# A change to a kernel

A Trainium2 kernel in raw Bass. Each change is traced through the code before it is run; then its result is given, and at the end why.

## The inputs

From the reference program:

~~~python
D_MODEL = 1024
BATCH = 1
SEQ = 512
DEPTH = 2
HEAD_DIM = 64
BLOCK = 128
EPS = 1e-6
NEG = -1e30
A_HEADS = 8
A_KV_HEADS = 2
IDX_HEADS = 8
IDX_DIM = 64
TOPK_MAX = 256
LRU_WIDTH = 512
LRU_BLOCKS = 8
CONV_WIDTH = 4
LRU_C = 8.0
C_HEADS = 8
Q_LORA = 256
KV_LORA = 128
QK_NOPE = 64
QK_ROPE = 32
V_DIM = 64
ROPE_THETA = 10000.0
D_HEADS = 8
D_KV_HEADS = 2
WINDOW = 128
N_BRANCH = 4
BRANCH_WIDTH = 512
N_ALIBI = A_HEADS + D_HEADS
D_FF = 2816
IN_SPLITS = (A_HEADS * HEAD_DIM, A_KV_HEADS * HEAD_DIM, A_KV_HEADS * HEAD_DIM,
             IDX_HEADS * IDX_DIM, IDX_DIM, IDX_HEADS,
             LRU_WIDTH, LRU_WIDTH,
             Q_LORA, KV_LORA + QK_ROPE,
             D_HEADS * HEAD_DIM, D_KV_HEADS * HEAD_DIM, D_KV_HEADS * HEAD_DIM,
             N_BRANCH * D_MODEL)
IN_WIDTH = sum(IN_SPLITS)
kernel_name = "hybrid_gated_dsa_rglru_mla_swa_macaron"
gather_rows = jax.vmap(lambda rows, idx: rows[idx])
~~~

The reference program's inputs, by name, type and shape:

~~~text
x: float32 [1, 512, 1024]
c: float32 [1, 1024]
w_ada: float32 [2, 1024, 9216]
b_ada: float32 [2, 9216]
norm_g: float32 [2, 6, 1024]
ffn1_w_in: float32 [2, 1024, 5632]
ffn1_w_out: float32 [2, 2816, 1024]
w_in: float32 [2, 1024, 7656]
conv_w: float32 [2, 4, 512]
conv_b: float32 [2, 512]
lru_wa: float32 [2, 8, 64, 64]
lru_ba: float32 [2, 512]
lru_wx: float32 [2, 8, 64, 64]
lru_bx: float32 [2, 512]
lru_lambda: float32 [2, 512]
mla_g_q: float32 [2, 256]
mla_g_kv: float32 [2, 128]
mla_w_uq: float32 [2, 256, 768]
mla_w_ukv: float32 [2, 128, 1024]
swa_sinks: float32 [2, 8]
w_branch: float32 [2, 4, 512, 1024]
w_out: float32 [2, 1024, 1024]
ffn2_w_in: float32 [2, 1024, 5632]
ffn2_w_out: float32 [2, 2816, 1024]
~~~

## The kernel

This version passes the check below. Parts that the changes do not touch are left out, as marked.

~~~python
from contextlib import ExitStack
import numpy as np
import concourse.bass as bass
from concourse import mybir
F32 = mybir.dt.float32
F32R = mybir.dt.float32r
ALU = mybir.AluOpType
ACT = mybir.ActivationFunctionType
AX_X = mybir.AxisListType.X
P = 128
DEPTH, D, T, FF = 2, 1024, 512, 2816
KD = D // P
TB = T // P
FT = FF // P
HEADS, HD = 8, 64
NOPE, ROPE = 64, 32
TOPK = min(256, T // 4)
NADA = 9
EPS = 1e-6
BIG = 1e30
A_SCALE = HD ** -0.5
C_SCALE = (NOPE + ROPE) ** -0.5
SLOPES = [2.0 ** (-8.0 * i / 16) for i in range(1, 17)]
SLOPE = {"D": SLOPES[:8], "A": SLOPES[8:]}
LRU_T = 512 // P
UNROLL = 4
RING, LEAD = 4, 3
# ... lines 28 to 33 left out
NPAR = _at
# ... lines 35 to 42 left out
S_SLOTS, PT_SLOTS = 4, 3
def mixer_schedule():
    def halves(units):
        for it in units:
# ... lines 47 to 49 left out
        queue = [(a, b, len(items), list(items)) for a, b, items in fills]
# ... lines 51 to 102 left out
MIXER = list(mixer_schedule())
# ... lines 104 to 109 left out
MIX_UNITS = [it for it in MIXER if it[0] in UNIT_KINDS]
# ... lines 111 to 118 left out
FFN_UNITS = 2 * FT + FT
U_FFN = (0, FFN_UNITS + len(MIX_UNITS))
U_MIX = FFN_UNITS
UNITS = 2 * FFN_UNITS + len(MIX_UNITS)
assert UNITS % RING == 0
# ... lines 124 to 130 stand in the diff
def ada_chunks(l, f):
    return ADA_FFN[f] - (2 if f == 1 and l == DEPTH - 1 else 0)
def ends(l, n):
    return l == DEPTH - 1 and n == 2
class Signal:
    def __init__(self, sem, per_layer, start=0):
# ... lines 137 to 143 stand in the diff
        def at(name, shape, dt, where):
            return nc.alloc_sbuf_tensor_at(name, shape, dt, offset=base + where)
        K = 1024
        x = at("x", [P, TB, D], F32, 0)
        hH = at("h_high", [P, KD, T], F32R, 16 * K)
        hL = at("h_low", [P, KD, T], F32R, 32 * K)
        raw = at("w_raw", [P, RING, 1024], F32, 48 * K)
        wH = at("w_high", [P, RING, 1024], F32R, 64 * K)
        wL = at("w_low", [P, RING, 1024], F32R, 80 * K)
        M0 = 96 * K
        fH = at("ffn_high", [P, FT, T], F32R, M0)
        fL = at("ffn_low", [P, FT, T], F32R, M0 + FT * 2 * K)
        Z0 = M0 + 88 * K
# ... lines 157 to 160 left out
        silu_c = at("silu_c", [P, D], F32, X0 + 8 * K)
# ... lines 162 to 174 stand in the diff
        hu = at("h_full", [P, 2, 2 * P], F32, X0 + 10 * K)
        yH = [at(f"y_high{i}", [P, 4, T], F32R, M0 + 16 * K * i) for i in range(2)]
# ... lines 177 to 224 left out
        ident = tiny("ident", P)
        ones = tiny("ones", P)
        parv = tiny("parv", NPAR + 1)
        mone = parv[:, NPAR:NPAR + 1]
        all_par = at("all_par", [P, DEPTH, NPAR], F32, C0 + marks["at"])
        marks["at"] += (4 * DEPTH * NPAR + 31) // 32 * 32
        mod = tiny("mod", NADA * KD)
        vecA = tiny("vec_scale", KD)
        vecC = tiny("vec_gate", KD)
        mod_sum = tiny("mod_sum", KD)
        ms = tiny("mean_sq", 8)
        rs = tiny("rstd_tok", 8)
        mhalf = tiny("minus_half", 8)
# ... lines 238 to 241 left out
        recip = tiny("recip", 8)
        skt = tiny("sink_tmp", 16)
        ssq0, ssq0e, ssq1, msy, rsy = (wi[:, TB * i:TB * (i + 1)] for i in range(5))
        sx = wi[:, 20:20 + 2 * TB]
        sxe, msx, rsx = wi[:, 28:28 + TB], rsum[:, 0:TB], rsum[:, TB:2 * TB]
# ... lines 247 to 251 left out
        bank = [ctx.enter_context(nc.psum_tensor(f"bank{i}", [P, T], F32)) for i in range(8)]
        def sig(name, per_layer, start=0):
            return Signal(ctx.enter_context(nc.semaphore(name)), per_layer, start)
        per_slot = UNITS // RING
        raw_full = [sig(f"raw_full{i}", 16 * per_slot) for i in range(RING)]
        hi_ready = [sig(f"hi_ready{i}", per_slot) for i in range(RING)]
        lo_ready = [sig(f"lo_ready{i}", per_slot, 1) for i in range(RING)]
        unit_done = [sig(f"unit_done{i}", per_slot, 1) for i in range(RING)]
        consts_in = sig("consts_in", 0)
        x_loaded = sig("x_loaded", 0)
        ada_full = [sig(f"ada_full{i}", 16 * NADA * 4) for i in range(2)]
        ada_used = sig("ada_used", 8 * NADA, 2)
        ada_start_in = [sig(f"ada_start_in{i}", 0) for i in range(ADA_GROUPS)]
        ada_free = sig("ada_free", 2)
        c_tanh = sig("c_tanh", 0)
        silu_ready = sig("silu_ready", 0)
        silu_saved = sig("silu_saved", 0)
        silu_in = sig("silu_in", C_IN)
# ... lines 270 to 274 left out
        NB = 3
        CN = 3
# ... lines 277 to 287 left out
        y_done = sig("y_done", (TB - 1) * NB)
        ssq1_ready = sig("ssq1_ready", TB * NB)
# ... lines 290 to 303 stand in the diff
        v_evicted = sig("v_evicted", V_USES, 2)
# ... lines 305 to 352 left out
        def split_high(eng, l, u, i=0):
            l, slot, n = use_of(l, u)
            eng.wait_ge(raw_full[slot].sem, raw_full[slot].at(l, 16 * (n + i + 1)))
            eng.wait_ge(unit_done[slot].sem, unit_done[slot].at(l, n + i))
            eng.activation(wH[:, slot], raw[:, slot], ACT.Copy).then_inc(hi_ready[slot].sem, 1)
        def split_low(eng, l, u, i=0):
            l, slot, n = use_of(l, u)
            eng.wait_ge(hi_ready[slot].sem, hi_ready[slot].at(l, n + i + 1))
            eng.tensor_tensor(wL[:, slot], raw[:, slot], wH[:, slot].bitcast(F32), ALU.subtract
                              ).then_inc(lo_ready[slot].sem, 1)
        def unit_ready(eng, l, u, i=0):
            l, slot, n = use_of(l, u)
            eng.wait_ge(lo_ready[slot].sem, lo_ready[slot].at(l, n + i + 1))
            return slot
# ... lines 367 to 369 left out
        def product(eng, o, slot, col, rows, rhs_h, rhs_l, first, last):
            a, b = wH[rows, slot, col:col + P], wL[rows, slot, col:col + P]
            eng.matmul(o, a, rhs_h, start=first, stop=False)
            eng.matmul(o, a, rhs_l, start=False, stop=False)
            return eng.matmul(o, b, rhs_h, start=False, stop=last)
        def token_product(eng, o, slot, kt, lhs_h, lhs_l, first, last):
            a, b = wH[:, slot, kt * T:(kt + 1) * T], wL[:, slot, kt * T:(kt + 1) * T]
            eng.matmul(o, lhs_h, a, start=first, stop=False)
# ... lines 378 to 385 stand in the diff
            else:
                wait_unit(eng, l, u_last)
        block = ctx.enter_context(nc.Block())
        @block.sync
# ... lines 390 to 407 stand in the diff
                    return
                sp.wait_ge(lo_ready[slot].sem, lo_ready[slot].at(ll, n + i))
                src = stream[bass.ds(l * UNITS + u + RING * i, 1)]
                sp.dma_start(raw[:, slot], src.rearrange("a p n -> p (a n)")).then_inc(raw_full[slot].sem, 16)
            def load_ada(s, src, l, n):
                sp.wait_ge(ada_used.sem, ada_used.at(l, n + s - 1))
                sp.dma_start(ada_raw[:, s % 2], src.rearrange("a b p n -> p (a b n)")).then_inc(
# ... lines 415 to 460 left out
        def _(pool):
# ... lines 462 to 490 stand in the diff
                        for pp in range(2):
                            pool.wait_ge(ffn_hi.sem, ffn_hi.at(l, f * FT + 2 * i + pp + 1))
                            m = bass.ds(2 * i + pp, 1)
                            pool.tensor_tensor(fL[:, m, :], act[:, pp:pp + 1, :], fH[:, m, :].bitcast(F32),
# ... lines 495 to 508 stand in the diff
            wait_unit(s, l, U_OF[it])
            s.activation(dst, bank_of(it)[:, :], ACT.Copy, scale=scale).then_inc(u_evicted.sem, 1)
        def merged_high(s, l, m0):
            for m in (m0, m0 + 1):
                s.wait_ge(merged_ready.sem, merged_ready.at(l, m + 1))
                s.activation(mH[:, m], merged[:, m], ACT.Copy).then_inc(mhi_ready.sem, 1)
# ... lines 515 to 683 left out
        def _(s):
            def gain_evict(l, n, b):
                s.wait_ge(gain_psum.sem, gain_psum.at(l, n + 1))
                s.activation(gain[:, 0:T], bank[b][:, :], ACT.Copy)
                s.activation(gain[:, T:D], bank[b + 1][:, :], ACT.Copy).then_inc(gain_ready.sem, 1)
            def squares_0(l, n, u):
                wait_unit(s, l, u)
                for tb in range(TB):
                    if tb > 1:
                        s.drain()
                    s.activation(junk[:, tb % 2], bank[4 + tb][:, :], ACT.Square, accum_out=ssq0[:, tb:tb + 1]
                                 ).then_inc(ssq0_ready.sem, 1)
# ... lines 696 to 741 stand in the diff
                        for pp in range(2):
# ... lines 743 to 745 left out
                            wait_unit(s, l, u0 + 2 * pp, i)
# ... lines 747 to 756 left out
                    if f == 0:
                        s.wait_ge(sp_in.sem, sp_in.at(l, 1))
                        s.activation(lt[1][:, :], lt[0][:, :], ACT.Exp, scale=-1.0).then_inc(sp_exp.sem, 1)
                    n = 2 * f
                    for q in range(FT - LEAD):
                        split_high(s, l, u0 + 2 * FT + q + LEAD)
                        if q == 3:
# ... lines 764 to 775 stand in the diff
        def lru_parameters(v, l):
            lam = parv[:, PAR["lam"]:PAR["lam"] + LRU_T]
# ... lines 778 to 956 left out
        def vector_attention(v, l, st):
# ... lines 958 to 985 left out
            if blk is not None:
# ... lines 987 to 989 left out
                v.tensor_tensor(yL[i][:, :, cols], bank[7][:, :].rearrange("p (t n) -> p t n", t=4),
                                yH[i][:, :, cols].bitcast(F32), ALU.subtract).then_inc(ylo_ready.sem, 1)
        @block.vector
        def _(v):
            def diagonal(dst, col):
                return v.tensor_tensor(dst, ident[:, None, :].broadcast_to([P, TB, P]),
                                       rs[:, col:col + TB][:, :, None].broadcast_to([P, TB, P]), ALU.mult)
# ... lines 997 to 1003 stand in the diff
                    if j >= 2:
# ... lines 1005 to 1011 left out
            def shift_col(which):
                c = SLOT_OF[[3, 6, 0][which]]
                return lambda j: mod[:, c * KD + j:c * KD + j + 1]
# ... lines 1015 to 1042 left out
            def mean_x(l, n, tb):
                c = slice(tb, tb + 1)
                v.wait_ge(sx_ready.sem, sx_ready.at(l, 2 * (TB * n + tb) + 2))
                v.tensor_scalar(sxe[:, c], sx[:, c], 1.0 / D, EPS, ALU.mult, ALU.add)
# ... lines 1047 to 1100 stand in the diff
                                       mod_sum[:, s:s + 1]).then_inc(ada_used.sem, 1)
            for slot in range(RING):
                v.sem_inc(lo_ready[slot].sem, 1)
            v.sem_inc(ada_used.sem, 2)
            v.sem_inc(pair_done.sem, 2)
# ... lines 1106 to 1135 stand in the diff
                    c0 = (ADA_OUT + 1) * f
# ... lines 1137 to 1178 left out
                    for q in range(FT - LEAD):
# ... lines 1180 to 1184 left out
                        if f == 0 and q < 8:
                            v.wait_ge(ada_full[q % 2].sem, ada_full[q % 2].at(l, 16 * (4 * ADA_OUT + q // 2 + 1)))
# ... lines 1187 to 1198 stand in the diff
            half = units // 2
            def step(q, kt, tb):
                a, j = q // half, q % half
                k = 2 * j + kt
                cols = slice(tb * P, (tb + 1) * P)
                return token_product(pe, bank[4 - 4 * a + tb][:, :], (u0 + q) % RING, kt, lhs_h[:, k, cols],
                                     lhs_l[:, k, cols], k == 0, k == units - 1)
            for q in range(units - RING):
# ... lines 1207 to 1215 left out
                mm.then_inc(unit_done[slot].sem, 1)
# ... lines 1217 to 1220 left out
            for tb in range(TB):
                for q in range(units - RING, units):
# ... lines 1223 to 1228 stand in the diff
                    mm.then_inc(y_done.sem, 1)
        def gain_spread(pe, l, n, b):
            pe.wait_ge(gain_in.sem, gain_in.at(l, n + 1))
            for i in range(2):
# ... lines 1233 to 1270 stand in the diff
                    it = it[1]
# ... lines 1272 to 1438 left out
        def tensor_values(pe, l, st):
# ... lines 1440 to 1446 left out
            for i in range(keys(g)[4]):
                for e in range(2):
# ... lines 1449 to 1451 left out
                    mm = pe.matmul(bank[7][HD * e:HD * e + HD, pair * P:(pair + 1) * P], vv,
                                   pt_sb[(g - 1 + e) % PT_SLOTS][:, i * P:(i + 1) * P], start=i == 0,
                                   stop=i == nk - 1)
            mm.then_inc(pv_done.sem, 1)
        @block.tensor
# ... lines 1457 to 1463 stand in the diff
                    def turn(i, units=range(4)):
                        for j in units:
# ... lines 1466 to 1468 left out
                            for k in range(KD):
                                mm = product(pe, bank[j][:, :], slot, k * P, slice(0, P), hH[:, k], hL[:, k], k == 0,
# ... lines 1471 to 1477 stand in the diff
                    def k_ready(k):
# ... lines 1479 to 1494 left out
    at = 0
# ... lines 1496 to 1517 left out
    for it in MIX_UNITS:
# ... lines 1519 to 1546 left out
    half = ROPE // 2
# ... lines 1548 to 1553 left out
    mixc = np.concatenate([dist, causal, (rope * np.float32(-C_SCALE)).astype(np.float32), rope, window], axis=1)
    return np.concatenate([np.eye(P), np.ones((P, P))], axis=1).astype(np.float32), mixc.astype(np.float32)
def kernel(**inputs):
# ... lines 1557 to 1564 left out
    stream = np.concatenate(parts, axis=0)
# ... lines 1566 to 1572 stand in the diff
        g, gn = _feature_major(a["norm_g"][l]), _feature_major(a["norm_g"][nxt[l]])
# ... lines 1574 to 1579 left out
    pars = np.stack(pars, axis=1)
    par0 = np.concatenate([_feature_major(a["b_ada"][0])[:, :2 * KD], _feature_major(a["norm_g"][0])[:, :KD]], axis=1)
    lruw = np.zeros((DEPTH, P, 2 * LRU_T, P), np.float32)
    for i, name in enumerate(("lru_wa", "lru_wx")):
        for n in range(8):
            rows = slice(64 * (n % 2), 64 * (n % 2) + 64)
            lruw[:, rows, LRU_T * i + n // 2, rows] = a[name][:, n]
# ... lines 1587 to 1592 stand in the diff
    arrays = {k: np.ascontiguousarray(v) for k, v in arrays.items()}
    nc = bacc.Bacc("TRN2", target_bir_lowering=False, num_devices=1)
    args = [nc.dram_tensor(k, v.shape, F32, kind="ExternalInput").ap() for k, v in arrays.items()]
    args.append(nc.dram_tensor("out", (P, TB, D), F32, kind="ExternalOutput").ap())
# ... lines 1597 to 1600 left out
~~~

## The check

Each version is built for the chip and then run in the instruction-level simulator with its race detector on. The run must end, and the outputs must be finite and agree with the reference within bounds. A version can fail by a data race, a semaphore race, a deadlock, NaN or inf, wrong values, a read of memory that it has not written, or a refusal by the build. The simulator fills memory that was never written with NaN and refuses most reads of bytes that still belong to an earlier tile.

## Change 1, to the kernel above

~~~diff
--- before.py
+++ after.py
@@ -124,7 +124,7 @@
 U_OF = {it: U_MIX + i for i, it in enumerate(MIX_UNITS)}
 ADA_FFN = (5, 3)
 ADA_OUT = ADA_FFN[0]
-ADA_GROUPS = 8
+ADA_GROUPS = KD
 ADA_ROWS = [[[], [0], [1], [2]], [[3], [4], [5, 6], [7]]]
 ADA_LOADS = [[[], [0, 1], [2], [3]], [[4], [5], [6], [7]]]
 C_IN = 32
@@ -137,7 +137,7 @@
         self.sem, self.per_layer, self.start = sem, per_layer, start
     def at(self, l, n):
         return l * self.per_layer + (self.start + n)
-def trunk_kernel(nc, stream, ada, ada0, pars, par0, cvec, consts, mixc, lruw, x_in, out):
+def trunk_kernel(nc, stream, ada, ada0, pars, par0, cvec, ccol, consts, mixc, lruw, x_in, out):
     with ExitStack() as ctx:
         base = 16512
         marks = {}
@@ -162,13 +162,14 @@
         ada_start = at("ada_start", [P, 2 * KD, D], F32, M0)
         c_row = at("c_row", [P, D], F32, M0 + 64 * K)
         silu_start = at("silu_start", [P, D], F32, M0 + 68 * K)
+        x_start = at("x_start", [P, TB, D], F32, M0 + 72 * K)
         silu_dram = nc.dram_tensor("silu_row", (1, D), F32, kind="Internal").ap()
         sq = at("squares", [P, 2, T], F32, Z0)
         diag2 = at("diag2", [P, 2, TB, P], F32, Z0 + 4 * K)
         tu = at("norm_tmp", [P, 2, T], F32, X0 + 8 * K)
         gain = at("post_gain", [P, D], F32, Z0)
         gain_diag = at("gain_diag", [P, 2, 4, P], F32, Z0 + 4 * K)
-        diag = at("rstd_diag", [P, TB, P], F32, Z0 + 4 * K)
+        xn = [at(f"x_norm{i}", [P, T], F32, Z0 + 4 * K * i) for i in range(2)]
         junk = at("squares_out", [P, 2, T], mybir.dt.bfloat16, Z0 + 6 * K)
         yg0 = at("y_gain_0", [P, TB, T], F32, X0)
         yg1 = at("y_gain_1", [P, T], F32, X0 + 8 * K)
@@ -290,14 +291,27 @@
         msy_ready = sig("msy_ready", TB * NB)
         rsy_ready = sig("rsy_ready", TB * NB)
         x_ready = sig("x_ready", 2 * TB * NB)
-        sx_ready = sig("sx_ready", 2 * TB * NB, 2 * TB)
-        msx_ready = sig("msx_ready", TB * NB, TB)
-        rsx_ready = sig("rsx_ready", TB * NB, TB)
-        diag_ready = sig("diag_ready", TB * NB, TB)
-        tr_ready = sig("h_t_ready", KD * NB)
-        hu_ready = sig("h_full_ready", 2 * KD * NB)
-        hh_ready = sig("h_high_ready", 2 * KD * NB + CN)
-        h_ready = sig("h_ready", 2 * KD * NB + CN)
+        sx_ready = sig("sx_ready", 2 * TB * NB)
+        msx_ready = sig("msx_ready", TB * NB)
+        rsx_ready = sig("rsx_ready", TB * NB)
+        xn_ready = sig("x_norm_ready", TB * NB)
+        tr_ready = sig("h_t_ready", 4 * TB * NB, -4 * TB)
+        hu_ready = sig("h_full_ready", 2 * KD * NB, -2 * KD)
+        hh_ready = sig("h_high_ready", 2 * KD * NB + CN, -2 * KD)
+        h_ready = sig("h_ready_even", KD * NB + CN, -KD)
+        ho_ready = sig("h_ready_odd", KD * NB, -KD)
+        late_in = sig("late_consts_in", 0)
+        silu_col_ready = sig("silu_col_ready", 0)
+        start_sq = sig("start_squares", 0)
+        start_ms = sig("start_mean", 0)
+        start_rs = sig("start_rstd", 0)
+        start_xn = sig("start_x_norm", 0)
+        start_scale = sig("start_scale", 0)
+        start_vec = sig("start_vectors", 0)
+        start_tr = sig("start_x_t", 0)
+        start_hu = sig("start_h_full", 0)
+        start_hh = sig("start_h_high", 0)
+        start_h = sig("start_h", 0)
         mixc_in = sig("mixer_consts_in", 16)
         lru_in = sig("lru_w_in", 16)
         u_evicted = sig("u_evicted", len(U_BANK), 2)
@@ -378,8 +392,12 @@
             eng.matmul(o, lhs_l, a, start=False, stop=False)
             return eng.matmul(o, lhs_h, b, start=False, stop=last)
         def h_at(n):
-            return 2 * KD * (n + 1) + (CN if n == 1 else 0)
-        H_C = 2 * KD * 2
+            return 2 * KD * (n + 1) + (CN if n >= 1 else 0)
+        def even_at(n):
+            return KD * (n + 1) + (CN if n >= 1 else 0)
+        HH_C, H_C = 2 * KD * 2, KD * 2
+        def tr_at(n, tb):
+            return 4 * TB * (n + 1) + 4 * tb
         def wait_y(eng, l, n, tb, u_last):
             if tb < TB - 1:
                 eng.wait_ge(y_done.sem, y_done.at(l, (TB - 1) * n + tb + 1))
@@ -390,18 +408,17 @@
         def _(sp):
             sp.dma_start(c_row[:, :], cvec.partition_broadcast(P)).then_inc(consts_in.sem, 16)
             sp.dma_start(parv[:, 0:3 * KD], par0).then_inc(consts_in.sem, 16)
+            sp.dma_start(skt[:, 0:KD], ccol).then_inc(consts_in.sem, 16)
             sp.dma_start(ident[:, :], consts[:, 0:P]).then_inc(consts_in.sem, 16)
-            sp.dma_start(ones[:, :], consts[:, P:2 * P]).then_inc(consts_in.sem, 16)
-            sp.dma_start(all_par[:, :, :], pars).then_inc(consts_in.sem, 16)
-            rows = 2 * KD // ADA_GROUPS
-            for g in range(ADA_GROUPS):
-                sp.dma_start(ada_start[:, rows * g:rows * (g + 1)], ada0[:, rows * g:rows * (g + 1)]
-                             ).then_inc(ada_start_in[g].sem, 16)
-                if g == ADA_GROUPS // 2 - 1:
+            sp.dma_start(x[:, :, :], x_in).then_inc(x_loaded.sem, 16)
+            for g in range(KD):
+                sp.dma_start(ada_start[:, 2 * g:2 * g + 2], ada0[:, 2 * g:2 * g + 2]).then_inc(ada_start_in[g].sem, 16)
+                if g == 0:
                     for u in range(LEAD):
                         sp.dma_start(raw[:, u], stream[u]).then_inc(raw_full[u].sem, 16)
-                    sp.dma_start(x[:, :, :], x_in).then_inc(x_loaded.sem, 16)
             sp.dma_start(raw[:, LEAD], stream[LEAD]).then_inc(raw_full[LEAD].sem, 16)
+            sp.dma_start(ones[:, :], consts[:, P:2 * P]).then_inc(late_in.sem, 16)
+            sp.dma_start(all_par[:, :, :], pars).then_inc(late_in.sem, 16)
             def load_unit(l, u, i=0):
                 ll, slot, n = use_of(l, u)
                 if ll == DEPTH:
@@ -462,29 +479,42 @@
             pool.memset(mhalf[:, :], -0.5).then_inc(setup_done.sem, 1)
             pool.memset(mone, -1.0).then_inc(setup_done.sem, 1)
             pool.wait_ge(setup_done.sem, 2)
-            def rstd_diag(l, n, tb):
+            def rstd_y(l, n, tb):
+                c = slice(tb, tb + 1)
+                pool.wait_ge(msy_ready.sem, msy_ready.at(l, TB * n + tb + 1))
+                pool.tensor_tensor(rsy[:, c], msy[:, c], mhalf[:, 0:1], ALU.pow).then_inc(rsy_ready.sem, 1)
+            def rstd_x(l, n, tb):
                 c = slice(tb, tb + 1)
                 pool.wait_ge(msx_ready.sem, msx_ready.at(l, TB * n + tb + 1))
                 pool.tensor_tensor(rsx[:, c], msx[:, c], mhalf[:, 0:1], ALU.pow).then_inc(rsx_ready.sem, 1)
-                pool.wait_ge(rsx_ready.sem, rsx_ready.at(l, TB * n + tb + 1))
-                pool.tensor_tensor(diag[:, tb], ident[:, :], rsx[:, c].broadcast_to([P, P]), ALU.mult
-                                   ).then_inc(diag_ready.sem, 1)
-            def closing(l, n):
-                for tb in range(TB):
-                    c = slice(tb, tb + 1)
-                    pool.wait_ge(msy_ready.sem, msy_ready.at(l, TB * n + tb + 1))
-                    pool.tensor_tensor(rsy[:, c], msy[:, c], mhalf[:, 0:1], ALU.pow).then_inc(rsy_ready.sem, 1)
-                    if not ends(l, n):
-                        rstd_diag(l, n, tb)
+            def h_low_odd(l, n, i):
+                pair, j = i // KD, i % KD
+                cols = slice(2 * P * pair, 2 * P * (pair + 1))
+                pool.wait_ge(hh_ready.sem, hh_ready.at(l, h_at(n) + i + 1))
+                pool.tensor_tensor(hL[:, j, cols], hu[:, i % 2], hH[:, j, cols].bitcast(F32), ALU.subtract
+                                   ).then_inc(ho_ready.sem, 1)
+            def boundary(l, n, u_last):
+                for tb in range(TB - 1):
+                    rstd_y(l, n, tb)
+                    if tb < 2:
+                        rstd_x(l, n, tb)
+                split_low(pool, l, u_last + 1)
+                h_low_odd(l, n, 1)
+                rstd_x(l, n, 2)
+                h_low_odd(l, n, 3)
+                rstd_y(l, n, 3)
+                h_low_odd(l, n, 5)
+                rstd_x(l, n, 3)
+                for i in range(7, 2 * KD, 2):
+                    h_low_odd(l, n, i)
             def reciprocals(l, g):
                 _, b, h, _, _ = keys(g)
                 c = 8 * (b % 2) + h
                 pool.wait_ge(probs_ready.sem, probs_ready.at(l, g + 1))
                 pool.tensor_tensor(recip[:, g % 8:g % 8 + 1], rsum[:, c:c + 1], mone, ALU.pow
                                    ).then_inc(recip_ready.sem, 1)
-            pool.wait_ge(consts_in.sem, 16 * 5)
-            for tb in range(TB):
-                rstd_diag(0, -1, tb)
+            pool.wait_ge(start_ms.sem, 1)
+            pool.tensor_tensor(rsx, msx, mhalf[:, 0:TB], ALU.pow).then_inc(start_rs.sem, 1)
             for l in range(DEPTH):
                 for f in range(2):
                     def turn(i):
@@ -495,14 +525,18 @@
                                                ALU.subtract).then_inc(ffn_lo.sem, 1)
                     with pool.Fori(0, FT // 2) as i:
                         turn(i)
-                    closing(l, 2 * f)
+                    if ends(l, 2 * f):
+                        for tb in range(TB):
+                            rstd_y(l, 2 * f, tb)
+                    else:
+                        boundary(l, 2 * f, U_FFN[f] + FFN_UNITS - 1)
                     if f == 0:
                         pool.wait_ge(ms_ready.sem, ms_ready.at(l, 1))
                         pool.tensor_tensor(rs[:, 0:2 * TB], ms[:, 0:2 * TB], mhalf[:, 0:2 * TB], ALU.pow
                                            ).then_inc(rs_ready.sem, 1)
                         for g in range(NS):
                             reciprocals(l, g)
-                        closing(l, 1)
+                        boundary(l, 1, U_OF[("out", KD - 1)])
         def bank_of(it):
             return bank[2 if it == ("in", "ckv", 0) else U_BANK[it] % 2]
         def evict(s, l, it, dst, scale=1.0):
@@ -696,46 +730,79 @@
             def squares_x(tb, half):
                 s.activation(junk[:, half], x[:, tb, T * half:T * half + T], ACT.Square,
                              accum_out=sx[:, TB * half + tb:TB * half + tb + 1]).then_inc(sx_ready.sem, 1)
-            def closing(l, n, u_last):
-                for tb in range(TB):
-                    s.drain()
-                    wait_y(s, l, n, tb, u_last)
-                    s.activation(junk[:, 0], bank[tb][:, :], ACT.Square, accum_out=ssq1[:, tb:tb + 1]
-                                 ).then_inc(ssq1_ready.sem, 1)
-                    if ends(l, n):
-                        continue
+            def squares_y(l, n, tb, u_last):
+                s.drain()
+                wait_y(s, l, n, tb, u_last)
+                s.activation(junk[:, 0], bank[tb][:, :], ACT.Square, accum_out=ssq1[:, tb:tb + 1]
+                             ).then_inc(ssq1_ready.sem, 1)
+            def squares_of_x(l, n, tb):
+                for half in range(2):
+                    s.wait_ge(x_ready.sem, x_ready.at(l, 2 * (TB * n + tb) + half + 1))
+                    squares_x(tb, half)
+            def x_norm(l, n, tb):
+                s.wait_ge(rsx_ready.sem, rsx_ready.at(l, TB * n + tb + 1))
+                if tb > 0:
+                    s.wait_ge(tr_ready.sem, tr_ready.at(l, tr_at(n, tb)))
+                for half in range(2):
+                    op = s.activation(xn[half][:, :], x[:, tb, T * half:T * half + T], ACT.Copy,
+                                      scale=rsx[:, tb:tb + 1])
+                op.then_inc(xn_ready.sem, 1)
+            def h_high(l, n, i):
+                pair, j = i // KD, i % KD
+                s.wait_ge(hu_ready.sem, hu_ready.at(l, 2 * KD * (n + 1) + i + 1))
+                s.activation(hH[:, j, 2 * P * pair:2 * P * (pair + 1)], hu[:, i % 2], ACT.Copy
+                             ).then_inc(hh_ready.sem, 1)
+            def boundary(l, n, u_last):
+                for tb in range(TB - 1):
+                    squares_y(l, n, tb, u_last)
                     if tb == 2:
                         split_high(s, l, u_last + 1)
-                    for half in range(2):
-                        s.wait_ge(x_ready.sem, x_ready.at(l, 2 * (TB * n + tb) + half + 1))
-                        squares_x(tb, half)
-                    if tb == 2:
-                        split_high(s, l, u_last + 2)
-                        split_high(s, l, u_last + 3)
-            def opening(l, n, u_first):
-                for i in range(2 * KD):
-                    pair, j = i // KD, i % KD
-                    if i == KD:
-                        split_high(s, l, u_first + LEAD)
-                    s.wait_ge(hu_ready.sem, hu_ready.at(l, 2 * KD * (n + 1) + i + 1))
-                    s.activation(hH[:, j, 2 * P * pair:2 * P * (pair + 1)], hu[:, i % 2], ACT.Copy
-                                 ).then_inc(hh_ready.sem, 1)
+                    squares_of_x(l, n, tb)
+                    if tb < 2:
+                        x_norm(l, n, tb)
+                split_high(s, l, u_last + 2)
+                h_high(l, n, 0)
+                h_high(l, n, 1)
+                split_high(s, l, u_last + 3)
+                squares_y(l, n, 3, u_last)
+                x_norm(l, n, 2)
+                h_high(l, n, 2)
+                h_high(l, n, 3)
+                squares_of_x(l, n, 3)
+                for i in range(4, KD):
+                    h_high(l, n, i)
+                x_norm(l, n, 3)
+                split_high(s, l, u_last + 4)
+                for i in range(KD, 2 * KD):
+                    h_high(l, n, i)
             def shift_col(which):
                 c = SLOT_OF[[3, 6, 0][which]]
                 return lambda j: mod[:, c * KD + j:c * KD + j + 1]
-            s.wait_ge(consts_in.sem, 16 * 5)
+            s.wait_ge(consts_in.sem, 16 * 4)
             s.activation(silu_start[:, :], c_row[:, :], ACT.Tanh, scale=0.5).then_inc(c_tanh.sem, 1)
+            s.activation(skt[:, KD:2 * KD], skt[:, 0:KD], ACT.Tanh, scale=0.5).then_inc(c_tanh.sem, 1)
+            s.wait_ge(x_loaded.sem, 16)
+            for tb in range(2):
+                if tb:
+                    s.drain()
+                s.activation(junk[:, :, :].rearrange("p a n -> p (a n)"), x[:, tb], ACT.Square,
+                             accum_out=sx[:, tb:tb + 1]).then_inc(start_sq.sem, 1)
+            s.wait_ge(start_rs.sem, 1)
+            for tb in range(TB):
+                s.activation(x_start[:, tb], x[:, tb], ACT.Copy, scale=rsx[:, tb:tb + 1]).then_inc(start_xn.sem, 1)
             for u in range(LEAD):
-                s.wait_ge(raw_full[u].sem, 16)
-                s.wait_ge(unit_done[u].sem, 1)
-                s.activation(wH[:, u], raw[:, u], ACT.Copy).then_inc(hi_ready[u].sem, 1)
-            s.wait_ge(x_loaded.sem, 16)
-            for i in range(2 * TB):
-                if i % 2 == 0:
-                    s.drain()
-                squares_x(i // 2, i % 2)
+                split_high(s, 0, u)
+            for j in range(KD):
+                s.wait_ge(start_tr.sem, j + 1)
+                s.wait_ge(start_vec.sem, j + 1)
+                if j >= 2:
+                    s.wait_ge(start_h.sem, j - 1)
+                s.activation(tu[:, j % 2], bank[4 + j % 4][:, :], ACT.Identity, scale=vecA[:, j:j + 1],
+                             bias=mod[:, 7 * KD + j:7 * KD + j + 1]).then_inc(start_hu.sem, 1)
+                s.drain()
+                s.activation(hH[:, j], tu[:, j % 2], ACT.Copy).then_inc(start_hh.sem, 1)
+            split_high(s, 0, LEAD)
             for l in range(DEPTH):
-                opening(l, -1, U_FFN[0])
                 for f in range(2):
                     u0 = U_FFN[f]
                     def turn(i, first=False):
@@ -764,12 +831,15 @@
                             gain_evict(l, n, 0)
                         if q == FT // 2:
                             squares_0(l, n, u0 + 2 * FT + FT // 2 - 1)
-                    closing(l, n, u0 + FFN_UNITS - 1)
+                    u_last = u0 + FFN_UNITS - 1
+                    if ends(l, n):
+                        for tb in range(TB):
+                            squares_y(l, n, tb, u_last)
+                    else:
+                        boundary(l, n, u_last)
                     if f == 0:
-                        opening(l, 0, U_MIX)
                         scalar_mixer(s, l, split_high, gain_evict, squares_0)
-                        closing(l, 1, U_OF[("out", KD - 1)])
-                        opening(l, 1, U_FFN[1])
+                        boundary(l, 1, U_OF[("out", KD - 1)])
         def pars_load(v, l):
             v.tensor_copy(parv[:, 0:NPAR], all_par[:, bass.ds(l, 1), :].rearrange("p a n -> p (a n)"))
             v.drain()
@@ -997,7 +1067,7 @@
             def normalise(l):
                 g = PAR["g_q"]
                 def low(j):
-                    v.wait_ge(hh_ready.sem, hh_ready.at(l, H_C + j + 1))
+                    v.wait_ge(hh_ready.sem, hh_ready.at(l, HH_C + j + 1))
                     v.tensor_tensor(yL[0][:, j], tu[:, j % 2], yH[0][:, j].bitcast(F32), ALU.subtract
                                     ).then_inc(h_ready.sem, 1)
                 for j in range(CN):
@@ -1047,54 +1117,55 @@
                 v.drain()
                 v.scalar_tensor_tensor(msx[:, c], sx[:, TB + tb:TB + tb + 1], 1.0 / D, sxe[:, c], ALU.mult, ALU.add
                                        ).then_inc(msx_ready.sem, 1)
-            def closing(l, n, u_last):
-                for tb in range(TB):
-                    c = slice(tb, tb + 1)
-                    v.wait_ge(ssq1_ready.sem, ssq1_ready.at(l, TB * n + tb + 1))
-                    v.scalar_tensor_tensor(msy[:, c], ssq1[:, c], 1.0 / D, ssq0e[:, c], ALU.mult, ALU.add
-                                           ).then_inc(msy_ready.sem, 1)
-                    v.tensor_tensor(yg1[:, :], bank[tb][:, :], gain[:, T:D], ALU.mult)
-                    v.drain()
-                    v.wait_ge(rsy_ready.sem, rsy_ready.at(l, TB * n + tb + 1))
-                    for half, y in ((0, yg0[:, tb]), (1, yg1[:, :])):
-                        xt = x[:, tb, T * half:T * half + T]
-                        v.scalar_tensor_tensor(xt, y, rsy[:, c], xt, ALU.mult, ALU.add).then_inc(x_ready.sem, 1)
-                    if ends(l, n):
-                        v.drain()
-                        continue
-                    if tb == 2:
-                        split_low(v, l, u_last + 1)
-                    if tb < TB - 1:
-                        mean_x(l, n, tb)
-                    if tb == 2:
-                        split_low(v, l, u_last + 2)
-                        split_low(v, l, u_last + 3)
+            def new_x(l, n, tb):
+                c = slice(tb, tb + 1)
+                v.wait_ge(ssq1_ready.sem, ssq1_ready.at(l, TB * n + tb + 1))
+                v.scalar_tensor_tensor(msy[:, c], ssq1[:, c], 1.0 / D, ssq0e[:, c], ALU.mult, ALU.add
+                                       ).then_inc(msy_ready.sem, 1)
+                v.tensor_tensor(yg1[:, :], bank[tb][:, :], gain[:, T:D], ALU.mult)
                 v.drain()
-            def opening(l, n, u_first):
-                shift = shift_col(n % NB)
-                def low(i):
+                v.wait_ge(rsy_ready.sem, rsy_ready.at(l, TB * n + tb + 1))
+                for half, y in ((0, yg0[:, tb]), (1, yg1[:, :])):
+                    xt = x[:, tb, T * half:T * half + T]
+                    v.scalar_tensor_tensor(xt, y, rsy[:, c], xt, ALU.mult, ALU.add).then_inc(x_ready.sem, 1)
+            def boundary(l, n, u_last):
+                shift = shift_col(n)
+                def two(i):
+                    for e in (i, i + 1):
+                        pair, j = e // KD, e % KD
+                        if e >= 2:
+                            if e % 2:
+                                v.wait_ge(ho_ready.sem, ho_ready.at(l, KD * (n + 1) + e // 2))
+                            else:
+                                v.drain()
+                        if j % 2 == 0:
+                            v.wait_ge(tr_ready.sem, tr_ready.at(l, tr_at(n, 2 * pair + 1) + j // 2 + 1))
+                        v.tensor_scalar(hu[:, e % 2], bank[4 + j // 2][:, 2 * P * (j % 2):2 * P * (j % 2 + 1)],
+                                        vecA[:, j:j + 1], shift(j), ALU.mult, ALU.add).then_inc(hu_ready.sem, 1)
                     pair, j = i // KD, i % KD
                     cols = slice(2 * P * pair, 2 * P * (pair + 1))
                     v.wait_ge(hh_ready.sem, hh_ready.at(l, h_at(n) + i + 1))
-                    v.tensor_tensor(hL[:, j, cols], hu[:, i % 2], hH[:, j, cols].bitcast(F32), ALU.subtract
+                    v.tensor_tensor(hL[:, j, cols], hu[:, 0], hH[:, j, cols].bitcast(F32), ALU.subtract
                                     ).then_inc(h_ready.sem, 1)
-                for i in range(2 * KD):
-                    j = i % KD
-                    if i == 2 and (n >= 0 or l > 0):
-                        mean_x(l, n, TB - 1)
-                    if i == KD:
-                        split_low(v, l, u_first + LEAD)
-                    if i >= 2:
-                        v.drain()
-                    if j % 2 == 0:
-                        v.wait_ge(tr_ready.sem, tr_ready.at(l, KD * (n + 1) + i // 2 + 1))
-                    v.tensor_scalar(hu[:, i % 2], bank[4 + j // 2][:, 2 * P * (j % 2):2 * P * (j % 2 + 1)],
-                                    vecA[:, j:j + 1], shift(j), ALU.mult, ALU.add).then_inc(hu_ready.sem, 1)
-                    if j >= 1:
-                        low(i - 1)
-                    if j == KD - 1:
-                        low(i)
+                for tb in range(TB - 1):
+                    new_x(l, n, tb)
+                    if tb < 2:
+                        mean_x(l, n, tb)
+                two(0)
+                split_low(v, l, u_last + 2)
+                mean_x(l, n, 2)
+                split_low(v, l, u_last + 3)
+                two(2)
                 v.drain()
+                new_x(l, n, 3)
+                two(4)
+                mean_x(l, n, 3)
+                two(6)
+                split_low(v, l, u_last + 4)
+                for i in range(KD, 2 * KD, 2):
+                    two(i)
+                v.drain()
+                v.wait_ge(ho_ready.sem, ho_ready.at(l, KD * (n + 1) + KD))
             def ada_step(s):
                 row = ada_raw[:, s % 2]
                 v.tensor_tensor_reduce(row, row, silu_c[:, :], 1.0, 0.0, ALU.mult, ALU.add,
@@ -1106,30 +1177,44 @@
             v.sem_inc(ffn_lo.sem, 2)
             v.sem_inc(u_evicted.sem, 2)
             v.sem_inc(v_evicted.sem, 2)
-            v.wait_ge(c_tanh.sem, 1)
-            v.wait_ge(consts_in.sem, 16 * 5)
+            b1 = mod_sum
+            v.wait_ge(consts_in.sem, 16 * 4)
+            v.tensor_scalar(b1[:, :], parv[:, KD:2 * KD], 1.0, None, ALU.add)
+            v.wait_ge(c_tanh.sem, 2)
+            v.scalar_tensor_tensor(skt[:, KD:2 * KD], skt[:, KD:2 * KD], 1.0, skt[:, 0:KD], ALU.add, ALU.mult)
             v.scalar_tensor_tensor(silu_start[:, :], silu_start[:, :], 1.0, c_row[:, :], ALU.add, ALU.mult)
             v.drain()
+            v.tensor_scalar(recip[:, :], skt[:, KD:2 * KD], 0.5, None, ALU.mult).then_inc(silu_col_ready.sem, 1)
             v.tensor_scalar(silu_start[:, :], silu_start[:, :], 0.5, None, ALU.mult).then_inc(silu_ready.sem, 1)
             v.drain()
-            for g in range(2 * KD):
-                if g == KD:
+            v.wait_ge(x_loaded.sem, 16)
+            for tb in (2, 3):
+                v.tensor_tensor_reduce(c_row[:, :], x[:, tb], x[:, tb], 1.0, 0.0, ALU.mult, ALU.add, sx[:, tb:tb + 1])
+                v.drain()
+            v.wait_ge(start_sq.sem, 2)
+            v.tensor_scalar(msx, sx[:, 0:TB], 1.0 / D, EPS, ALU.mult, ALU.add).then_inc(start_ms.sem, 1)
+            def start_low(j):
+                v.wait_ge(start_hh.sem, j + 1)
+                v.tensor_tensor(hL[:, j], tu[:, j % 2], hH[:, j].bitcast(F32), ALU.subtract).then_inc(start_h.sem, 1)
+            for j in range(KD):
+                v.wait_ge(ada_start_in[j].sem, 16)
+                v.tensor_tensor_reduce(ada_start[:, 2 * j], ada_start[:, 2 * j], silu_start[:, :], 1.0, parv[:, j:j + 1],
+                                       ALU.mult, ALU.add, mod[:, 7 * KD + j:7 * KD + j + 1])
+                v.drain()
+                v.wait_ge(start_scale.sem, j + 1)
+                v.scalar_tensor_tensor(vecA[:, j:j + 1], bank[3][:, j:j + 1], b1[:, j:j + 1],
+                                       parv[:, 2 * KD + j:2 * KD + j + 1], ALU.add, ALU.mult).then_inc(start_vec.sem, 1)
+                if j == 1:
                     for u in range(LEAD):
-                        v.wait_ge(hi_ready[u].sem, 1)
-                        v.tensor_tensor(wL[:, u], raw[:, u], wH[:, u].bitcast(F32), ALU.subtract
-                                        ).then_inc(lo_ready[u].sem, 1)
-                if g == 2 * KD - 4:
-                    for tb in range(TB):
-                        mean_x(0, -1, tb)
-                v.wait_ge(ada_start_in[g * ADA_GROUPS // 16].sem, 16)
-                v.tensor_tensor_reduce(ada_start[:, g], ada_start[:, g], silu_start[:, :], 1.0, parv[:, g:g + 1],
-                                       ALU.mult, ALU.add, mod[:, 7 * KD + g:7 * KD + g + 1])
-            v.drain()
-            v.scalar_tensor_tensor(vecA[:, :], mod[:, 8 * KD:9 * KD], 1.0, parv[:, 2 * KD:3 * KD], ALU.add, ALU.mult)
+                        split_low(v, 0, u)
+                if j >= 1:
+                    start_low(j - 1)
+            start_low(KD - 1)
+            split_low(v, 0, LEAD)
+            v.wait_ge(late_in.sem, 32)
             for l in range(DEPTH):
                 v.drain()
                 pars_load(v, l)
-                opening(l, -1, U_FFN[0])
                 v.sem_inc(ada_free.sem, 1)
                 for f in range(2):
                     u0 = U_FFN[f]
@@ -1187,12 +1272,15 @@
                             ada_step(q)
                         if f == 0 and q == 8:
                             add_bias(ADA_OUT)
-                    closing(l, n, u0 + FFN_UNITS - 1)
+                    if ends(l, n):
+                        for tb in range(TB):
+                            new_x(l, n, tb)
+                            v.drain()
+                    else:
+                        boundary(l, n, u0 + FFN_UNITS - 1)
                     if f == 0:
-                        opening(l, 0, U_MIX)
                         vector_mixer(v, l, diagonal, normalise, gain_build, gains_0)
-                        closing(l, 1, U_OF[("out", KD - 1)])
-                        opening(l, 1, U_FFN[1])
+                        boundary(l, 1, U_OF[("out", KD - 1)])
                         v.sem_inc(ada_free.sem, 1)
             v.drain()
         def out_stage(pe, l, n, u0, units, lhs_h, lhs_l, k_ready, banks_1, extra):
@@ -1223,6 +1311,8 @@
                     slot = unit_ready(pe, l, u0 + q)
                     for kt in range(2):
                         mm = step(q, kt, tb)
+                    if q == units - RING + 1 and tb >= 2 and not ends(l, n):
+                        h_block(pe, l, n, tb - 2)
                     if tb == TB - 1:
                         mm.then_inc(unit_done[slot].sem, 1)
                 if tb < TB - 1:
@@ -1233,38 +1323,83 @@
                 mm = pe.matmul(bank[b + i][:, :], ones[:, :], gain_diag[:, i].rearrange("p t n -> p (t n)"), start=True,
                                stop=True)
             mm.then_inc(gain_psum.sem, 1)
-        def opening(pe, l, n, units):
-            def h_block(tb):
-                pe.wait_ge(diag_ready.sem, diag_ready.at(l, TB * n + tb + 1))
-                for j in range(KD):
-                    at = 2 * P * (j % 2) + P * (tb % 2)
-                    mm = pe.matmul(bank[4 + j // 2][:, at:at + P], x[:, tb, j * P:(j + 1) * P], diag[:, tb],
-                                   start=True, stop=True)
-                    if tb % 2 and j % 2:
-                        mm.then_inc(tr_ready.sem, 1)
+        def h_block(pe, l, n, tb):
+            pe.wait_ge(xn_ready.sem, xn_ready.at(l, TB * n + tb + 1))
+            if tb >= 2:
+                pe.wait_ge(hu_ready.sem, hu_ready.at(l, 2 * KD * (n + 1) + KD))
+            for j in range(KD):
+                to = 2 * P * (j % 2) + P * (tb % 2)
+                mm = pe.transpose(bank[4 + j // 2][:, to:to + P], xn[j // 4][:, (j % 4) * P:(j % 4 + 1) * P], ident[:, :])
+                if j % 2:
+                    mm.then_inc(tr_ready.sem, 1)
+        def opening(pe, l, n, u_first):
+            def h_wait(pair, k):
+                i = KD * pair + k
+                if i % 2:
+                    pe.wait_ge(ho_ready.sem, ho_ready.at(l, KD * (n + 1) + i // 2 + 1))
+                else:
+                    pe.wait_ge(h_ready.sem, h_ready.at(l, even_at(n) + i // 2 + 1))
+            def unit_product(pair, k, j, slot):
+                cols = slice(2 * P * pair, 2 * P * (pair + 1))
+                return product(pe, bank[j][:, cols], slot, k * P, slice(0, P), hH[:, k, cols], hL[:, k, cols], k == 0,
+                               k == KD - 1)
             def products(pair, k):
-                cols = slice(2 * P * pair, 2 * P * (pair + 1))
-                pe.wait_ge(h_ready.sem, h_ready.at(l, h_at(n) + KD * pair + k + 1))
+                h_wait(pair, k)
                 for j, slot in enumerate(slots):
-                    mm = product(pe, bank[j][:, cols], slot, k * P, slice(0, P), hH[:, k, cols], hL[:, k, cols], k == 0,
-                                 k == KD - 1)
+                    mm = unit_product(pair, k, j, slot)
                     if pair == 1 and k == KD - 1:
                         mm.then_inc(unit_done[slot].sem, 1)
-            h_block(0)
-            h_block(1)
-            slots = [unit_ready(pe, l, u) for u in units]
-            pe.wait_ge(diag_ready.sem, diag_ready.at(l, TB * n + 3))
-            for k in range(KD - 2):
+            slots = []
+            for j in range(LEAD):
+                slots.append(unit_ready(pe, l, u_first + j))
+                for k in range(2):
+                    if j == 0:
+                        h_wait(0, k)
+                    unit_product(0, k, j, slots[j])
+            for k in range(2, KD - 2):
                 products(0, k)
-            pe.wait_ge(h_ready.sem, h_ready.at(l, h_at(n) + KD))
-            h_block(2)
-            h_block(3)
-            for k in range(KD - 2, KD):
-                products(0, k)
+            h_block(pe, l, n, 2)
+            products(0, KD - 2)
+            h_block(pe, l, n, 3)
+            products(0, KD - 1)
             for k in range(KD):
                 products(1, k)
+        def first_opening(pe):
+            def scale_row(j):
+                pe.wait_ge(ada_start_in[j].sem, 16)
+                if j >= 1:
+                    pe.wait_ge(start_vec.sem, j)
+                for k in range(KD):
+                    mm = pe.matmul(bank[3][:, j:j + 1], ada_start[:, 2 * j + 1, k * P:(k + 1) * P], recip[:, k:k + 1],
+                                   start=k == 0, stop=k == KD - 1)
+                mm.then_inc(start_scale.sem, 1)
+            def x_tile(j):
+                if j >= 4:
+                    pe.wait_ge(start_hu.sem, j - 3)
+                for tb in range(TB):
+                    mm = pe.transpose(bank[4 + j % 4][:, tb * P:(tb + 1) * P], x_start[:, tb, j * P:(j + 1) * P],
+                                      ident[:, :])
+                mm.then_inc(start_tr.sem, 1)
+            pe.wait_ge(silu_col_ready.sem, 1)
+            scale_row(0)
+            pe.wait_ge(start_xn.sem, TB)
+            for j in range(4):
+                x_tile(j)
+            slots = None
+            for k in range(KD):
+                if k + 1 < KD:
+                    scale_row(k + 1)
+                if 4 <= k + 3 < KD:
+                    x_tile(k + 3)
+                pe.wait_ge(start_h.sem, k + 1)
+                if k == 0:
+                    slots = [unit_ready(pe, 0, u) for u in range(LEAD)]
+                for j, slot in enumerate(slots):
+                    mm = product(pe, bank[j][:, :], slot, k * P, slice(0, P), hH[:, k], hL[:, k], k == 0, k == KD - 1)
+                    if k == KD - 1:
+                        mm.then_inc(unit_done[slot].sem, 1)
         def tensor_mixer(pe, l):
-            opening(pe, l, 0, [U_OF[it] for it in MIXER[:LEAD]])
+            opening(pe, l, 0, U_MIX)
             for it in MIXER[LEAD:]:
                 first, last = (True, False) if it[0] == "half" else (it not in HALVED, True)
                 if it[0] == "half":
@@ -1457,7 +1592,9 @@
         def _(pe):
             for slot in range(RING):
                 pe.sem_inc(unit_done[slot].sem, 1)
-            pe.wait_ge(consts_in.sem, 16 * 5)
+            pe.wait_ge(consts_in.sem, 16 * 4)
+            first_opening(pe)
+            pe.wait_ge(late_in.sem, 32)
             for l in range(DEPTH):
                 for f in range(2):
                     u0 = U_FFN[f]
@@ -1471,7 +1608,10 @@
                                              k == KD - 1)
                             mm.then_inc(unit_done[slot].sem, 1)
                     pe.wait_ge(pair_done.sem, pair_done.at(l, f * FT))
-                    opening(pe, l, 1 if f else -1, [u0 + j for j in range(LEAD)])
+                    if f == 1:
+                        opening(pe, l, 1, u0)
+                    elif l > 0:
+                        opening(pe, l - 1, 2, UNITS)
                     turn(0, range(LEAD, 4))
                     with pe.Fori(1, FT // 2) as i:
                         turn(i)
@@ -1566,7 +1706,8 @@
     w_ada = a["w_ada"].reshape(DEPTH, D, NADA, KD, P).transpose(0, 2, 3, 4, 1)
     nxt = [min(l + 1, DEPTH - 1) for l in range(DEPTH)]
     ada = np.concatenate([np.concatenate([w_ada[l, 2:], w_ada[nxt[l], :2]]) for l in range(DEPTH)])
-    ada0 = w_ada[0, :2].reshape(2 * KD, P, D).transpose(1, 0, 2)
+    scale0 = a["w_ada"][0][:, D:2 * D].reshape(KD, P, KD, P).transpose(1, 2, 0, 3).reshape(P, KD, D)
+    ada0 = np.stack([w_ada[0, 0].transpose(1, 0, 2), scale0], axis=2).reshape(P, 2 * KD, D)
     pars = []
     for l in range(DEPTH):
         b, bn = _feature_major(a["b_ada"][l]), _feature_major(a["b_ada"][nxt[l]])
@@ -1587,6 +1728,7 @@
     consts, mixc = _constants()
     arrays = {
         "stream": stream, "ada": ada, "ada0": ada0, "pars": pars, "par0": par0, "cvec": a["c"],
+        "ccol": a["c"][0].reshape(KD, P).T,
         "consts": consts, "mixc": mixc, "lruw": lruw,
         "x_in": a["x"][0].reshape(TB, P, D).transpose(1, 0, 2),
     }
~~~

### Trace

1. Hunks in order.
- `ADA_GROUPS = KD` (still 8). New argument `ccol`. `x_start` at M0+72K. `diag` is replaced by `xn` at Z0 and Z0+4K.
- Signals renumbered: n=-1 is gone, `ho_ready` is added, and there are twelve start-up signals.
- `h_at`, `even_at`, `HH_C`, `H_C`, `tr_at`.
- sync: four constants, x, the `ada_start` groups, late constants.
- gpsimd: `rstd_y`, `rstd_x`, `h_low_odd`, `boundary`, with one `split_low` moved here.
- scalar: `x_norm`, `h_high`, `boundary`, new start.
- vector: `new_x`, `two`, `boundary`, new start.
- tensor: `h_block` inside `out_stage`, `opening`, `first_opening`, main loop.
- host: `scale0`, `ada0`, `ccol`.

2. Space. `x_start` is 4·1024·4 = 16 KiB, M0+72K to M0+88K = Z0. It meets neither `ada_start` (to 64K), `c_row` (64K to 68K) nor `silu_start` (68K to 72K). `xn[0]` is Z0..+2K and `xn[1]` is Z0+4K..+6K; `junk` starts at Z0+6K. There is no overlap inside the start.

3. Does `xn` destroy live data? `xn[0]` covers `gain[:, 0:T]`. `new_x` reads only `gain[:, T:D]`; the first half went into `yg0` earlier. `x_norm(0)` waits on `rsx_ready`, behind `msx_ready`, behind vector's `new_x` with its drain. `xn[1]` covers `gain_diag`, whose PE reads precede `gain_psum`, which scalar awaited in `gain_evict`. Closed.

4. Counts.
- `tr_ready`: 48 per layer, start -16. `tr_at(0,tb)` gives 4tb; `tr_at(2,0)` gives 32; layer 1 begins at 48. `h_block` adds 4 (odd j).
- `hh_ready`: 51 per layer. n=0 covers 1..16, `normalise` waits from 32-16 = 16 for 3, `h_at(1)` gives 35-16 = 19, `h_at(2)` gives 35, ending at 51.
- `h_ready`: 27 per layer. n=0 gives 8, `H_C` = 16-8 = 8, then 11, 19, 27.
- `ho_ready`: 24 per layer; bases 0, 8, 16.
- `sx_ready` at n=0 now starts at 0, and the start-up squares no longer increment it. All agree.

5. Start data. `ccol` is `[P, KD]` into `skt[:, 0:8]`; tanh goes to `skt[:, 8:16]`; vector waits `c_tanh` 2, forms (t+1)c, drains and halves into `recip`. `scale0[p, j, k*P+m]` is w[k*P+p, D+j*P+m], so the matmul with `recip[:, k:k+1]` sums over the inputs as it must. `b1` is b+1, so `vecA` = (scale+1+b)·g. The stacked row 2j is shift, 2j+1 scale, as read. `arrays` order places `ccol` after `cvec`, as the signature does.

6. Are the start's constants in? Four DMAs give 64, matching every printed `16 * 4`. `ones` and `all_par` use `late_in` 32, awaited by PE before the loop and by vector before `pars_load`. Pool no longer reads `ident`.

7. Start statistics. Scalar squares tiles 0 and 1, vector tiles 2 and 3 into `c_row`, after `c_tanh`. `start_sq` 2 and the drain precede `msx`. Pool awaits `start_ms`, scalar awaits `start_rs`. All four `sx` columns are written first.

8. Start loop by hand. PE `scale_row(0)` gives `start_scale` 1; vector j=0 gives `start_vec` 1; PE k=0 runs `scale_row(1)` and waits `start_h` 1. Vector j=1 has `start_scale` 2, does the three low splits (scalar split them before its j loop), then `start_low(0)`. Scalar j=0 needs only tr 1 and vec 1. Middle: PE k=1 runs `x_tile(4)` after `start_hu` 1, so bank 4 has been read. Last: k=7 needs `start_h` 8 from `start_low(KD - 1)`. No cycle.

9. Bank 3 carries PE writes and vector reads. `scale_row(j)` waits `start_vec` j, so no read is in flight; the PSUM page of the Trainium skill makes a same-bank overlap an error even at other columns, and this wait prevents it. `tu` reuse waits `start_h` j-1. Scalar drains between writing `tu` and reading it.

10. `tu` covers `silu_c` at X0+8K. The printed `ada_free` increment stays after the start; the load's own wait is left out, but the earlier `hu` at X0+10K overlapped the same tile, so the hazard is not new.

11. Boundary progress. PE at tb=2, second unit, wants `xn_ready` 1, which needs y tile 0 only. At tb=3 it first finishes unit `units-RING` (its `unit_done` frees `split_high(u_last + 1)`), then `h_block(1)`, whose `x_norm(1)` stands before `squares_y(2)` on scalar. `two(0)` needs `tr_at(n,1)+1`, met there. Scalar's splits +2 and +3 need units freed later in tb=3, with no wait back. Closed.

12. Later: pool `rstd_y(3)` follows `h_low_odd(3)`, needing `h_high(3)`, which scalar issues after `x_norm(2)`; `new_x(3)` then runs. `two(4)` e=5 needs `ho_ready` 2, from block 3. `mean_x(3)` needs `squares_of_x(3)`, ahead of `h_high(4)`. `rstd_x(3)` follows `h_low_odd(5)`. `x_norm(3)` needs tr 12, i.e. `h_block(2)`, which needs hu 8 from `two(6)`; e=7 there needs block 5's low. PE reaches `h_block(2)` after products k=0..5. No cycle.

13. PSUM at the boundary. `h_block(2)` overwrites the pair-0 columns only after hu 8. `two` reads bank 4+j//2 after both tokens and both j are done. PE's opening products in banks 0..2 require low(0), which follows `new_x(2)`; bank 3 is written after the opening, and low(8) follows `new_x(3)`.

14. `hu` reuse. Even e: vector itself read `hu[:, 0]`, then drains. Odd e: waits `ho_ready` e//2, and pool's read waited on scalar's. The final `ho_ready` wait at KD protects the buffer against the next use.

15. `lo_ready` now gets a pool increment. Can two increments meet one wait? Pool's needs `hi_ready`, which needs `unit_done` of the slot's former unit; vector's next on that slot needs this unit done. They are chained.

16. `junk` WAW: `squares_of_x(3)` waits `x_ready`, behind `ssq1_ready` of `squares_y(3)`; half 1 is covered by the latter's drain. `yg1`: drains stand before `new_x(1)`, `new_x(2)` and `new_x(3)`.

17. Legality. Pool touches only SBUF; the transposes are fp32 into fp32 PSUM; the bias and scale pointers are `[P,1]`. `opening(pe, l - 1, 2, UNITS)` goes through `use_of` as the splits past `u_last` do. Addresses of the mixer's merged operand are left out, so an alias with `hH` or X0+10K during the last out tile is not shown.

18. Forecast. Nothing printed fails. The riskiest new access is `h_high` and `two` working while PE still computes y tile 3; the `tr_ready`, `hu_ready` and `ho_ready` waits close the printed buffers. A pass is expected, with the unseen layout as the remaining doubt.

Verdict before the run: it passes the check (chance of passing: 80 in 100).

### Result

The version passed the check. It also gave the right result on a Trainium2 chip.

## Why change 1 passed

A near version failed with a data race:

~~~text
RaceCondition: Single-core race (core 0)
WRITE(silu_c_60) without proper synchronization with prior op READ(h_full_75) which is Activation instruction #765, but this WRITE is only synchronized with Activation instructions through #764. The current op is SDMA packets on HWDGE queue of SP (qSPDynamicHW) engines 0,1,2,3,4,5,6,7,8,9,10,11,12,13,14,15 (#225 on engine 0).
Prior Instruction I-3775 : ACT Activation wait:S[h_full_ready]>=32 out=[dt.float32r@h_high_50_set+3840:[[4096, 128], [1, 256]]] in=[dt.float32@h_full_75_set+256:[[512, 128], [1, 256]], 0, 1, 0] func=ActivationFunctionType.Copy  update:S[h_high_ready]++1
[cut]
~~~

From that version to this one:

~~~diff
--- before.py
+++ after.py
@@ -1166,4 +1166,5 @@
                     two(i)
                 v.drain()
+                v.wait_ge(ho_ready.sem, ho_ready.at(l, KD * (n + 1) + KD))
             def ada_step(s):
                 row = ada_raw[:, s % 2]
~~~

`hu` lies at X0+10K and fills 2 KiB. `silu_c` lies at X0+8K and fills 4 KiB, so loading it overwrites `hu`.

The old vector `opening` did every low half itself. It waited on `hh_ready` for each block and drained, so vector's later `v.sem_inc(ada_free.sem, 1)` followed every read of `hu`.

The change gives odd blocks to Pool. Vector's last wait in `two(14)` is for block 14, and its drain says nothing of scalar or Pool reading `hu[:, 1]` for block 15. The line `v.wait_ge(ho_ready.sem, ho_ready.at(l, KD * (n + 1) + KD))` restores the order. Pool increments `ho_ready` only after its own subtract, which waited on scalar's `hh_ready`.

The near version lacks only that line. Its message shows the block: `S[h_full_ready]>=32` is n=1, i=15 in layer 0. The input offset 256 is `hu[:, 1]`, and the output offset 3840 is 7·512+256. The SP DMA was ordered only through instruction #764, likely block 14. The DMA's own wait is left out; `ada_free`, raised right after `boundary(l, 1, ...)`, is its likely gate. Pool's read of the same bytes was equally uncovered, though the message does not name it.

The deciding rule comes from the message and the code: a drain on vector covers vector's work only.

The trace in hindsight. Step 14 decided it: "The final `ho_ready` wait at KD protects the buffer against the next use." It did not name that use, the `silu_c` load.

Step 10 is false: "the hazard is not new". The overlap of `hu` and `silu_c` is old, but formerly vector's own low halves awaited `hh_ready` for all 16 blocks. Now vector awaits only the eight even ones there, and the last odd read needs the added wait. That step also rested on the left-out wait of the load.

Step 18 named the work beside y tile 3 as the riskiest access; the near version broke at block 15 instead. The counts in steps 4, 8 and 12 recompute correctly. The simulator pass settles step 17's doubt about left-out addresses for the checker; the chip run shows only right values.

To carry over. When half of a buffer's reads move to another engine, find every semaphore by which the old engine released that memory, including to a DMA into an overlapping tile. Check that it now also waits for the new reader's last access.
